# A change to a kernel

A Trainium2 kernel in raw Bass. Each change is traced through the code before it is run; then its result is given, and at the end why.

## The inputs

From the reference program:

~~~python
D_MODEL = 1024
BATCH = 1
SEQ = 512
DEPTH = 2
N_A = DEPTH // 2
N_B = DEPTH - N_A
POOL_WINDOWS = (2, 4, 8, 16)
N_GROUPS = len(POOL_WINDOWS)
GROUP_DIM = D_MODEL // N_GROUPS
N_HEADS = 8
HEAD_DIM = D_MODEL // (2 * N_HEADS)
V_DIM = 2 * HEAD_DIM
QK_WIDTH = N_HEADS * 2 * HEAD_DIM
V_WIDTH = N_HEADS * V_DIM
D_FF = 4 * D_MODEL
N_BUCKETS = 32
MAX_DISTANCE = 128
Q_BLOCK = 128
EPS = 1e-6
kernel_name = "yoco_pool_diffattn_hybrid"
_drawn_inputs = setup_inputs
def setup_inputs(seed: int = 0) -> dict:
    key = jax.random.key(seed)
    ks = jax.random.split(key, 24)
    f = jnp.float32
    nrm = lambda k, shape, sc: jax.random.normal(k, shape, f) * sc
    return {
        "x": nrm(ks[0], (BATCH, SEQ, D_MODEL), 1.0),
        "norm_mix": 1.0 + nrm(ks[1], (DEPTH, D_MODEL), 0.05),
        "norm_mlp": 1.0 + nrm(ks[2], (DEPTH, D_MODEL), 0.05),
        "pool_w": nrm(ks[3], (N_A, N_GROUPS, GROUP_DIM, GROUP_DIM), GROUP_DIM ** -0.5),
        "pool_scale": 1.0 + nrm(ks[4], (N_A, D_MODEL), 0.05),
        "kv_norm": 1.0 + nrm(ks[5], (D_MODEL,), 0.05),
        "w_kv": nrm(ks[6], (D_MODEL, QK_WIDTH + V_WIDTH), D_MODEL ** -0.5),
        "k_norm": 1.0 + nrm(ks[7], (HEAD_DIM,), 0.05),
        "rel_bias": nrm(ks[8], (N_BUCKETS, N_HEADS), 0.5),
        "w_q": nrm(ks[9], (N_B, D_MODEL, QK_WIDTH), D_MODEL ** -0.5),
        "q_norm": 1.0 + nrm(ks[10], (N_B, HEAD_DIM), 0.05),
        "lam_q1": nrm(ks[11], (N_B, HEAD_DIM), 0.1),
        "lam_k1": nrm(ks[12], (N_B, HEAD_DIM), 0.1),
        "lam_q2": nrm(ks[13], (N_B, HEAD_DIM), 0.1),
        "lam_k2": nrm(ks[14], (N_B, HEAD_DIM), 0.1),
        "subln": 1.0 + nrm(ks[15], (N_B, V_DIM), 0.05),
        "w_o": nrm(ks[16], (N_B, V_WIDTH, D_MODEL), V_WIDTH ** -0.5),
        "w_mlp_in": nrm(ks[17], (DEPTH, D_MODEL, D_FF), D_MODEL ** -0.5),
        "w_mlp_out": nrm(ks[18], (DEPTH, D_FF, D_MODEL), D_FF ** -0.5),
    }
def setup_inputs(seed=0):
    import zlib
    import numpy as np
    out = dict(_drawn_inputs(seed))
    spreads = {}
    factors = {'k_norm': 5.429,
     'q_norm': 5.02,
     'lam_k1': 3.189,
     'lam_q2': 3.628,
     'lam_k2': 5.322,
     'subln': 3.271}
    for name, (base, spread) in spreads.items():
        noise = np.random.default_rng([zlib.crc32(name.encode()), seed]).standard_normal(out[name].shape)
        drawn = base * np.exp(spread * noise) if base else spread * noise
        out[name] = __import__('jax').numpy.asarray(drawn.astype(out[name].dtype))
    for name, factor in factors.items():
        out[name] = (out[name] * factor).astype(out[name].dtype)
    return out
~~~

## The kernel

This version passes the check below. Parts that the changes do not touch are left out, as marked.

~~~python
import math
import numpy as np
import concourse.bass as bass
from concourse import mybir
from contextlib import ExitStack
D = 1024
S = 512
P = 128
KC = D // P
TT = S // P
WINDOWS = (2, 4, 8, 16)
G = len(WINDOWS)
GD = D // G
H = 8
HD = D // (2 * H)
FF = 4 * D
NB = 32
MAXD = 128
EPS = 1e-6
LAMBDA_INIT = 0.8 - 0.6 * math.exp(-0.3)
MASKED = -3.0e38
REL = 640
BAND = P + max(WINDOWS) - 1
UNIT = 2048
U_POOL = 0
U_MLP = (1, 53)
U_HEAD = 33
U_WO = 49
UNITS = 85
NF = 2
HALF_CHUNKS = FF // P // 2
C_MIX, C_MLP, C_PSCALE, C_KV, C_QN, C_KN, C_SUB = 0, 16, 32, 40, 48, 49, 50
N_PARAM = 51
def distance_buckets():
    rel = np.arange(S - 1, -1, -1)
    exact = NB // 2
    nf = np.maximum(rel, 1).astype(np.float32)
    large = exact + (np.log(nf / np.float32(exact)) / np.float32(math.log(MAXD / exact)) * np.float32(NB - exact)).astype(np.int32)
    bucket = np.where(rel < exact, rel, np.minimum(large, NB - 1))
    return (np.arange(NB)[:, None] == bucket[None, :]).astype(np.float32)
def pooling_bands():
    bands = np.zeros((P, 2, G, BAND), np.float32)
    for g, w in enumerate(WINDOWS):
        for p in range(P):
            for n in range(p, min(p + w, BAND)):
                bands[p, 0, g, n] = np.float32(1) / np.float32(min(w, n + 1))
                bands[p, 1, g, n] = np.float32(1) / np.float32(w)
            bands[p, :, g, p] -= np.float32(1)
    return bands
def build_program(nc, x, norm_mix, norm_mlp, pool_w, pool_scale, kv_norm, w_kv, k_norm, rel_bias,
# ... lines 51 to 53 left out
    ALU, ACT = mybir.AluOpType, mybir.ActivationFunctionType
    ctx = ExitStack()
    with ctx:
        def sb(name, shape, dt=F32):
            return ctx.enter_context(nc.sbuf_tensor(name, shape, dt))
        def sem(name):
            return ctx.enter_context(nc.semaphore(name))
        xT = sb("xT", [P, KC, S])
        raw = [sb(f"raw{i}", [P, UNIT]) for i in range(2)]
        w_high_buf = [sb(f"w_high{i}", [P, UNIT], F32R) for i in range(2)]
        w_low_buf = [sb(f"w_low{i}", [P, UNIT], F32R) for i in range(2)]
# ... lines 65 to 75 left out
        rel_sb = sb("rel_sb", [NB, H])
        tok_ss = sb("tok_ss", [P, TT])
        tok_root = sb("tok_root", [P, TT])
        tok_rstd = sb("tok_rstd", [P, TT])
        norm_root = sb("norm_root", [P, 2 * TT])
        norm_rstd = sb("norm_rstd", [P, TT])
        lam_dots = sb("lam_dots", [P, 2])
        lam_exps = sb("lam_exps", [P, 2])
        neg_lam = sb("neg_lam", [P, 1])
        wait_cell = sb("wait_cell", [1, TT])
        rstd_bc = sb("rstd_bc", [P, S])[:, :]
        pass_cell = sb("pass_cell", [1, 1])
        table_cell = sb("table_cell", [P, 1])
        row_max = sb("row_max", [P, 8])
        neg_max = sb("neg_max", [P, 8])
        row_sum = sb("row_sum", [P, 8])
        row_inv = sb("row_inv", [P, 8])
        kq_root_buf = sb("kq_root_buf", [P, 16])
        kq_rstd_buf = sb("kq_rstd_buf", [P, 16])
        kq_sum_buf = sb("kq_sum_buf", [P, 16])
        o_sum_buf = sb("o_sum_buf", [P, TT])
        o_root_buf = sb("o_root_buf", [P, TT])
        o_rstd_buf = sb("o_rstd_buf", [P, TT])
        def region(at, n):
            return work[:, at:at + n]
# ... lines 101 to 122 left out
        def p1(i):
            return p1_all[:, P1_AT[i]:P1_AT[i] + P * (i + 1)]
        m_high_buf, m_low_buf = a_high_buf[:, KC:2 * KC, :], a_low_buf[:, KC:2 * KC, :]
        ACT_CHUNKS, DVE_CHUNKS = (4, 5, 6, 7, 0), (1, 2, 3)
# ... lines 127 to 130 left out
        AT_PLACE = [(0, 0), (1, 0), (2, 0), (1, 384)]
        AT_COLS = [512, 512, 256]
        bank = [ctx.enter_context(nc.psum_tensor(f"bank{i}", [P, S], F32)) for i in range(8)]
        O, I = bank[0:4], bank[4:8]
        scratch = nc.dram_tensor("bias_by_distance", (H, P, REL), F32, kind="Internal").ap()
        x_landed = [sem(f"x_landed{i}") for i in range(TT)]
        bands_landed = sem("bands_landed")
        params_landed = sem("params_landed")
        lam_landed = sem("lam_landed")
        bias_in_landed = sem("bias_in_landed")
        w_landed = [sem(f"w_landed{i}") for i in range(2)]
        bias_stored = sem("bias_stored")
        t_landed = sem("t_landed")
        out_stored = sem("out_stored")
        w_high = sem("w_high")
        w_low = sem("w_low")
        half_high = sem("half_high")
        half_low = sem("half_low")
        pool_low = sem("pool_low")
        w_used = sem("w_used")
        consts_ready = sem("consts_ready")
        zeros_ready = sem("zeros_ready")
        const_steps = sem("const_steps")
        params_turned = sem("params_turned")
        params_ready = sem("params_ready")
        bias_done = sem("bias_done")
        bias_rows_ready = sem("bias_rows_ready")
        tok_sq = sem("tok_sq")
        tok_rooted = sem("tok_rooted")
        tok_inverse = sem("tok_inverse")
        h_tok_ready = sem("h_tok_ready")
        h_tok_last = sem("h_tok_last")
# ... lines 163 to 226 left out
        o_ready = sem("o_ready")
        y_turned = sem("y_turned")
        y_copied = [sem(f"y_copied{i}") for i in range(2)]
        y_added = sem("y_added")
        CONST_STEPS = 3
        X_POOL = len(DVE_CHUNKS)
        X_MLP, X_WO = (X_POOL + 8, X_POOL + 32), X_POOL + 24
        H_POOL, H_MLP, H_K, H_Q, H_O = 0, (8, 40), 16, 24, 32
        OUT_MLP, OUT_WO = (0, 18), 12
        NORM_MLP, NORM_KV = (0, 2), 1
        WARM_UP = 8
        POOL_UNITS = [1] + [U_HEAD + 2 + 2 * h for h in range(H)] + [U_WO + 1]
        def landed(u0, i=0):
            count = 16 * (u0 // 2 + 1)
            if u0 % 2 and u0 >= U_WO:
                count += 16 * H + 16
            return count + 16 * i
        def head_landed(n):
            return 16 * (U_HEAD // 2) + 32 * (n + 1)
        pool_v = pool_w[0].rearrange("g (k p) n -> p g k n", p=P)
        wk_v = w_kv.rearrange("(k p) n -> p k n", p=P)
        wq_v = w_q[0].rearrange("(k p) n -> p k n", p=P)
        wo_v = w_o[0].rearrange("(k p) n -> p k n", p=P)
        win_v = [w_mlp_in[l].rearrange("(k p) n -> p k n", p=P) for l in range(2)]
        wout_v = [w_mlp_out[l].rearrange("(k p) n -> p k n", p=P) for l in range(2)]
        def tile3(t, k):
            return t[:, :].rearrange("p (k n) -> p k n", k=k)
        block = ctx.enter_context(nc.Block())
        @block.sync
        def _(sp):
# ... lines 257 to 267 left out
            sp.dma_start(param_rows[50:51, :], subln[0:1, :]).then_inc(params_landed, 16)
            sp.dma_start(raw[0][:, :].rearrange("p (g k n) -> p g k n", g=G, k=GD // P), pool_v).then_inc(w_landed[0], 16)
            sp.dma_start(tile3(raw[1], KC), win_v[0][:, :, 0:2 * P]).then_inc(w_landed[1], 16)
            sp.dma_start(bucket_sb[0:NB, :], bucket_rows).then_inc(bias_in_landed, 16)
            sp.dma_start(rel_sb[:, :], rel_bias).then_inc(bias_in_landed, 16)
            for v, lam in enumerate((lam_q1, lam_k1, lam_q2, lam_k2)):
                sp.dma_start(lam_sb[:, v, :], lam[0:1, :].to_broadcast([P, HD])).then_inc(lam_landed, 16)
            def slot_free(u):
                sp.wait_ge(w_low, u - 1)
            def load_in(l, u, s, column):
                slot_free(u)
                sp.dma_start(tile3(raw[s], KC), win_v[l][:, :, bass.ds(column, 2 * P)]).then_inc(w_landed[s], 16)
            def load_mlp(l):
                for half in range(2):
# ... lines 282 to 299 left out
            with sp.Fori(0, H) as n:
                slot_free(U_HEAD + 2 * n)
                sp.dma_start(tile3(raw[1][:, 0:1024], KC), wk_v[:, :, bass.ds(n * P, P)]).then_inc(w_landed[1], 16)
                sp.dma_start(tile3(raw[1][:, 1024:2048], KC), wq_v[:, :, bass.ds(n * P, P)]).then_inc(w_landed[1], 16)
                slot_free(U_HEAD + 1 + 2 * n)
                sp.dma_start(tile3(raw[0][:, 0:1024], KC), wk_v[:, :, bass.ds(D + n * P, P)]).then_inc(w_landed[0], 16)
            for f in range(NF):
                for q in range(2):
# ... lines 308 to 324 left out
        def _(pool):
            steps = [0]
            def done(instruction):
                steps[0] += 1
                instruction.then_inc(const_steps, 1)
                pool.wait_ge(const_steps, steps[0])
            pool.memset(a_high_buf[:, 0, :].bitcast(F32), 0.0).then_inc(zeros_ready, 1)
            done(pool.memset(ident[:, :], 0.0))
            done(pool.affine_select(out=ident[:, :], in_=ident[:, :], compare_op=ALU.not_equal, fill=1.0, base=0,
                                    pattern=[[-1, P]], channel_multiplier=1))
            done(pool.memset(all_ones[:, :], 1.0))
            pool.memset(eps[:, :], EPS).then_inc(consts_ready, 1)
            def split_low(u):
                pool.wait_ge(w_high, u + 1)
                pool.tensor_tensor(w_low_buf[u % 2][:, :], raw[u % 2][:, :], w_high_buf[u % 2][:, :].bitcast(F32), ALU.subtract)\
                    .then_inc(pool_low, 1)
            def split_low_halves(h, u):
                pool.wait_ge(half_high, h + 1)
                pool.tensor_tensor(w_low_buf[1][:, 0:UNIT // 2], raw[1][:, 0:UNIT // 2], w_high_buf[1][:, 0:UNIT // 2].bitcast(F32),
                                   ALU.subtract).then_inc(half_low, 1)
                pool.wait_ge(half_low, h + 1)
                pool.wait_ge(w_high, u + 1)
                pool.tensor_tensor(w_low_buf[1][:, UNIT // 2:], raw[1][:, UNIT // 2:], w_high_buf[1][:, UNIT // 2:].bitcast(F32),
                                   ALU.subtract).then_inc(pool_low, 1)
            split_low(POOL_UNITS[0])
            pool.wait_ge(bias_rows_ready, 2)
            pool.dma_start(scratch, bias_rows[0:H, :].unsqueeze(1).to_broadcast([H, P, REL])).then_inc(bias_stored, 16)
            pool.wait_ge(bias_stored, 16)
            pool.wait_ge(w_used, U_HEAD)
            for q in (q_hi, q_lo):
                done(pool.memset(q[0][HD:P, :].bitcast(F32), 0.0))
                done(pool.memset(q[1][0:HD, :].bitcast(F32), 0.0))
            for h in range(H):
                if h:
                    pool.wait_ge(s_taken, 8 * h)
                pool.dma_start(bias_tile, bass.AP(tensor=scratch.tensor, offset=h * P * REL + P - 1, ap=[[REL - 1, P], [1, S]]))\
                    .then_inc(t_landed, 16)
                split_low_halves(h, POOL_UNITS[1 + h])
            split_low(POOL_UNITS[1 + H])
        @block.scalar
        def _(act):
            def split_high(u, s, landed_count, cols=UNIT):
                act.wait_ge(w_landed[s], landed_count)
                if not isinstance(u, int) or u >= 2:
                    act.wait_ge(w_used, u - 1)
                act.activation(w_high_buf[s][:, 0:cols], raw[s][:, 0:cols], ACT.Copy).then_inc(w_high, 1)
            def split_high_first(u, landed_count):
                act.wait_ge(w_landed[1], landed_count)
                act.wait_ge(w_used, u - 1)
                act.activation(w_high_buf[1][:, 0:UNIT // 2], raw[1][:, 0:UNIT // 2], ACT.Copy).then_inc(half_high, 1)
            def split_high_rest():
                act.activation(w_high_buf[1][:, UNIT // 2:], raw[1][:, UNIT // 2:], ACT.Copy).then_inc(w_high, 1)
            def input_high(dst, src, gain):
                act.activation(dst, src, ACT.Copy, scale=gain).then_inc(h_high, 1)
            def norm_squares(n, chunks=range(KC)):
                for c in chunks:
                    if c >= 3:
                        act.wait_ge(norm_sum, 7 * n + c - 2)
                    act.activation(ssum if c == 0 else ring[(c - 1) % 2], xT[:, c, :], ACT.Square).then_inc(norm_sq, 1)
            def norm_root_step(n):
                act.wait_ge(norm_stat, n + 1)
                act.activation(norm_root[:, :], O[3][:, 0:2 * TT], ACT.Sqrt, scale=1.0 / D, bias=eps[:, 0:1])\
                   .then_inc(norm_rooted, 1)
            def prep_x(h_base, x_base, dst, gain, chunks=range(KC)):
                for c in chunks:
                    act.wait_ge(x_ready, x_base + c + 1)
                    input_high(dst[:, c, :], xT[:, c, :], params[:, gain + c:gain + c + 1])
            def hidden(c, k):
                for j in range(2):
                    cc, kk = c + j, k + j
                    s = j
                    act.wait_ge(z_taken, cc + 1)
                    if not isinstance(cc, int) or cc >= 2:
                        act.wait_ge(a_low, cc - 1)
                    act.activation(sq_buf[s], relu_buf[s], ACT.Square).then_inc(z_squared, 1)
                    act.wait_ge(z_squared, cc + 1)
                    act.activation(a_high_buf[:, bass.ds(kk, 1), :] if not isinstance(kk, int) else a_high_buf[:, kk, :],
                                   sq_buf[s], ACT.Copy).then_inc(a_high, 1)
            def mlp(l):
                for half in range(2):
                    u0, c0 = U_MLP[l] + 16 * half, 32 * l + 16 * half
                    first = 0
                    if half == 0:
                        split_high(u0 + 1, (u0 + 1) % 2, landed(u0 + 1))
                        norm_squares(NORM_MLP[l], range(0 if l == 0 else 4, KC))
                        split_high(u0 + 2, u0 % 2, landed(u0 + 2))
                        norm_root_step(NORM_MLP[l])
                        hidden(c0, 0)
                        hidden(c0 + 2, 2)
                        first = 1
                    with act.Fori(first, 4) as i:
                        for j in range(2):
                            split_high(u0 + 1 + j + 2 * i, (u0 + 1 + j) % 2, landed(u0 + 1 + j, i))
                            hidden(c0 + 2 * j + 4 * i, 2 * j + 4 * i)
                    for f in range(NF):
                        u = u0 + 8 + 4 * f + 1
                        if l == 1 and half == 1 and f == 0:
                            for q in range(4):
                                split_high(u + q, (u + q) % 2, landed(u + q))
                                if q in (1, 2):
                                    copy_residual(q - 1)
                        elif half == 1 and f == 1:
                            for q in range(3):
                                split_high(u + q, (u + q) % 2, landed(u + q))
                                if l == 0 and q == 0:
                                    prep_x(H_K, X_MLP[0] + 8, h_high_buf, C_KV, range(4))
                                    norm_squares(NORM_KV, range(4))
                            if l == 0:
                                split_high(U_HEAD, 1, head_landed(0))
                        else:
                            with act.Fori(0, 2) as r:
                                for j in range(2):
                                    split_high(u + j + 2 * r, (u + j) % 2, landed(u + j, r))
            act.wait_ge(consts_ready, 1)
            act.activation(tok_root[:, 0:1], eps[:, :], ACT.Sqrt).then_inc(tok_sq, 1)
            for i in range(TT):
                act.wait_ge(x_landed[i], 16)
                act.activation(h_tok[:, i, :], x_tok[:, i, :], ACT.Square, accum_out=tok_ss[:, i:i + 1]).then_inc(tok_sq, 1)
                if i >= TT - 2:
                    tiles = slice(0, TT - 1) if i == TT - 2 else slice(TT - 1, TT)
                    act.wait_ge(tok_sq, i + 2)
                    act.activation(tok_root[:, tiles], tok_ss[:, tiles], ACT.Sqrt, scale=1.0 / D, bias=eps[:, 0:1]).then_inc(tok_rooted, 1)
            act.wait_ge(xt_done, TT)
            for n, c in enumerate(ACT_CHUNKS):
                if n == 1:
                    act.wait_ge(tok_inverse, 2)
                    act.activation(h_tok[:, TT - 1, :], x_tok[:, TT - 1, :], ACT.Copy, scale=tok_rstd[:, TT - 1:TT]).then_inc(h_tok_last, 1)
                if n == 1:
                    act.wait_ge(params_turned, 1)
                    act.activation(params[:, :], I[0][:, 0:N_PARAM], ACT.Copy).then_inc(params_ready, 1)
                act.activation(xT[:, c, :], bank[c][:, :], ACT.Copy).then_inc(xt_copied, 1)
            act.wait_ge(params_ready, 1)
            for c in range(KC):
# ... lines 458 to 463 left out
                if c == 6:
                    act.wait_ge(bias_done, 1)
                    act.activation(bias_rows[0:H, 0:S], O[0][0:H, :], ACT.Copy).then_inc(bias_rows_ready, 1)
            act.wait_ge(lam_dot, 2)
            act.activation(lam_exps[:, :], lam_dots[:, :], ACT.Exp).then_inc(lam_exp, 1)
            prep_x(H_MLP[0], X_POOL, h_high_buf, C_MLP)
            mlp(0)
            def project(n):
                for b, dst in enumerate((ksq, qsq)):
                    act.wait_ge(kq_raw_turned, 2 * n + 1 + b)
                    act.activation(dst, I[b][:, :], ACT.Square).then_inc(kq_sq, 1)
            def kq_roots(n):
                act.wait_ge(kq_sum, 2 * n + 2)
                act.activation(kq_root_buf[:, :], kq_sum_buf[:, :], ACT.Sqrt, scale=1.0 / HD, bias=eps[:, 0:1]).then_inc(kq_rooted, 1)
            def kq_highs(n):
                act.wait_ge(kn_ready, n + 1)
                act.activation(k_hi, kf, ACT.Copy).then_inc(kq_high, 1)
                act.wait_ge(qn_ready, n + 1)
                for c in range(2):
                    r = slice(c * HD, (c + 1) * HD)
                    act.activation(q_hi[c][r, :], qf[r, :], ACT.Copy, scale=qk_gain[r, 0:1]).then_inc(kq_high, 1)
            def v_highs(n):
                act.wait_ge(v_turned, n + 1)
                act.activation(v_hi, I[2][:, :], ACT.Copy).then_inc(v_high, 1)
            def bring_table(f):
                act.activation(table_cell[:, :], eps[:, :], f).then_inc(table_in, 1)
            def exps(h, tiles=range(TT)):
                for i in tiles:
                    if i == 1:
                        v_highs(h)
                    act.wait_ge(max_ready, 4 * h + i + 1)
                    for c in range(2):
                        t = p1(i) if c == 0 else p2_ring[i % 2][:, 0:P * (i + 1)]
                        act.activation(t, t, ACT.Exp, bias=neg_max[:, 2 * i + c:2 * i + c + 1],
                                       accum_out=row_sum[:, 2 * i + c:2 * i + c + 1]).then_inc(exp_done, 1)
            def at_highs(h):
                act.wait_ge(at_done, h + 1)
                for b in range(3):
                    act.activation(a_high_buf[:, 12 + b, 0:AT_COLS[b]], O[b][:, 0:AT_COLS[b]], ACT.Copy).then_inc(at_high, 1)
            def o_squares(m, b):
                act.wait_ge(o_raw_turned, m + 1)
                act.activation(osq, b[:, :], ACT.Square).then_inc(o_sq, 1)
            def o_roots(m):
                act.wait_ge(o_sum, m + 1)
                act.activation(o_root_buf[:, :], o_sum_buf[:, :], ACT.Sqrt, scale=0.5 / HD, bias=eps[:, 0:1]).then_inc(o_rooted, 1)
            def o_copies(h):
                act.wait_ge(pv_done, h + 1)
                act.activation(of, O[3][:, :], ACT.Copy).then_inc(o_copied, 1)
            def o_high(k):
                act.wait_ge(o_ready, k + 1)
                input_high(w_o_high[:, k, :], o_all[:, k, :], sub_gain[:, 0:1])
# ... lines 515 to 528 left out
            kq_highs(0)
            def head(h, first):
                exps(h)
                if not first:
# ... lines 533 to 574 left out
            def copy_residual(f):
                for i in (0, 2):
                    act.wait_ge(y_turned, 4 * f + i + 1)
                    act.activation(out_sb[:, i, f * S:(f + 1) * S], I[i][:, :], ACT.Copy).then_inc(y_copied[0], 1)
            mlp(1)
        @block.vector
        def _(dve):
            def f32(t):
                return t.bitcast(F32)
            def split_low(u, s, cols=UNIT):
                dve.wait_ge(w_high, u + 1)
                dve.tensor_tensor(w_low_buf[s][:, 0:cols], raw[s][:, 0:cols], f32(w_high_buf[s][:, 0:cols]), ALU.subtract)\
                   .then_inc(w_low, 1)
            def pass_low(n):
                dve.wait_ge(pool_low, n + 1)
                dve.memset(pass_cell[:, :], 0.0).then_inc(w_low, 1)
            def input_low(dst, src, gain, high):
                dve.scalar_tensor_tensor(dst, src, gain, f32(high), ALU.mult, ALU.subtract).then_inc(h_low, 1)
            def prep_x(h_base, hi, lo, gain, chunks=range(KC)):
                for c in chunks:
                    dve.wait_ge(h_high, h_base + c + 1)
                    input_low(lo[:, c, :], xT[:, c, :], params[:, gain + c:gain + c + 1], hi[:, c, :])
            def norm_sums(n, chunks=range(1, KC)):
                for c in chunks:
                    dve.wait_ge(norm_sq, 8 * n + c + 1)
                    if c > 1:
                        dve.wait_ge(norm_sum, 7 * n + c - 1)
                    dve.tensor_tensor(ssum, ssum, ring[(c - 1) % 2], ALU.add).then_inc(norm_sum, 1)
            def norm_invert(n):
                dve.wait_ge(norm_rooted, n + 1)
                dve.reciprocal(norm_rstd[:, :], norm_root[:, :].rearrange("p (i b) -> p i b", b=2)[:, :, 0]).then_inc(norm_inverse, 1)
                dve.wait_ge(norm_inverse, n + 1)
                dve.tensor_copy(rexp.rearrange("p (i n) -> p i n", i=TT), norm_rstd[:, :].unsqueeze(2).to_broadcast([P, TT, P]))\
                   .then_inc(norm_spread, 1)
            def norm_keep(n):
                dve.wait_ge(norm_turned, n + 1)
                dve.tensor_copy(rstd_bc, O[2][:, :]).then_inc(rstd_ready, 1)
                dve.wait_ge(rstd_ready, n + 1)
            def hidden(u, n_in, c, k, odd):
                for j in range(2):
                    cc, kk = c + j, k + j
                    if j == 0:
                        dve.wait_ge(in_first, n_in + 1)
                    else:
                        dve.wait_ge(w_used, u + 1)
                    if not isinstance(cc, int) or cc >= 2:
                        dve.wait_ge(z_squared, cc - 1)
                    dve.scalar_tensor_tensor(relu_buf[j], I[2 * odd + j][:, :], 0.0, rstd_bc, ALU.max, ALU.mult)\
                       .then_inc(z_taken, 1)
                    dve.wait_ge(a_high, cc + 1)
                    hi = a_high_buf[:, kk, :] if isinstance(kk, int) else a_high_buf[:, bass.ds(kk, 1), :]
                    lo = a_low_buf[:, kk, :] if isinstance(kk, int) else a_low_buf[:, bass.ds(kk, 1), :]
                    dve.tensor_tensor(lo, sq_buf[j], f32(hi), ALU.subtract).then_inc(a_low, 1)
            def mlp(l):
                for half in range(2):
                    u0, c0 = U_MLP[l] + 16 * half, 32 * l + 16 * half
                    n0 = 16 * l + 8 * half
                    first = 0
                    if half == 0:
                        split_low(u0 + 1, (u0 + 1) % 2)
                        norm_sums(NORM_MLP[l], range(1 if l == 0 else 4, KC))
                        split_low(u0 + 2, u0 % 2)
                        norm_invert(NORM_MLP[l])
                        norm_keep(NORM_MLP[l])
                        hidden(u0, n0, c0, 0, 0)
                        hidden(u0 + 1, n0 + 1, c0 + 2, 2, 1)
                        first = 1
                    with dve.Fori(first, 4) as i:
                        for j in range(2):
                            split_low(u0 + 1 + j + 2 * i, (u0 + 1 + j) % 2)
                            hidden(u0 + j + 2 * i, n0 + j + 2 * i, c0 + 2 * j + 4 * i, 2 * j + 4 * i, j)
                    for f in range(NF):
                        last_phase = l == 1 and half == 1 and f == 1
                        if last_phase:
                            for q in range(3):
                                split_low(u0 + 13 + q, (u0 + 13 + q) % 2)
                        elif l == 1 and half == 1:
                            for q in range(4):
                                split_low(u0 + 9 + q, (u0 + 9 + q) % 2)
                                if q in (1, 2):
                                    copy_residual(q - 1)
                        elif half == 1 and f == 1:
                            for q in range(4):
                                split_low(u0 + 13 + q, (u0 + 13 + q) % 2)
                                if q == 0:
                                    dve.wait_ge(x_ready, X_MLP[0] + 12)
                                    prep_x(H_K, h_high_buf, h_low_buf, C_KV, range(4))
                                    norm_sums(NORM_KV, range(1, 4))
                        else:
                            with dve.Fori(0, 2) as r:
                                for j in range(2):
                                    u = u0 + 8 + 4 * f + 1 + j
                                    split_low(u + 2 * r, u % 2)
                        for m in range(4):
                            if m < 3:
                                dve.wait_ge(out_done, OUT_MLP[l] + 6 * half + 3 * f + m + 1)
                            else:
                                dve.wait_ge(w_used, u0 + 8 + 4 * f + 4)
                            if l == 1 and half == 1:
                                if m % 2 == 0:
                                    dve.wait_ge(y_copied[0], 2 * f + m // 2 + 1)
                                y = out_sb[:, m, f * S:(f + 1) * S]
                                dve.tensor_tensor(y, y, O[m][:, :], ALU.add).then_inc(y_added, 1)
                            else:
                                dve.tensor_tensor(xT[:, 4 * f + m, :], xT[:, 4 * f + m, :], O[m][:, :], ALU.add).then_inc(x_ready, 1)
            def copy_residual(f):
                for i in (1, 3):
                    dve.wait_ge(y_turned, 4 * f + i + 1)
                    dve.tensor_copy(out_sb[:, i, f * S:(f + 1) * S], I[i][:, :]).then_inc(y_copied[1], 1)
# ... lines 684 to 687 left out
            for i in range(TT - 1):
                if i == TT - 2:
                    dve.wait_ge(tok_rooted, 2)
                    dve.reciprocal(tok_rstd[:, TT - 1:TT], tok_root[:, TT - 1:TT]).then_inc(tok_inverse, 1)
                dve.tensor_scalar(h_tok[:, i, :], x_tok[:, i, :], tok_rstd[:, i:i + 1], None, ALU.mult).then_inc(h_tok_ready, 1)
            dve.wait_ge(xt_done, TT)
            for c in DVE_CHUNKS:
                dve.tensor_copy(xT[:, c, :], bank[c][:, :]).then_inc(x_ready, 1)
            dve.wait_ge(params_ready, 1)
            for c in range(KC):
# ... lines 698 to 701 left out
                if c == 4:
                    dve.wait_ge(lam_landed, 64)
                    for b in range(2):
                        dve.tensor_tensor_reduce(out=lam_junk, in0=lam_sb[:, 2 * b, :], in1=lam_sb[:, 2 * b + 1, :], scale=1.0,
                                                 scalar=0.0, op0=ALU.mult, op1=ALU.add, accum_out=lam_dots[:, b:b + 1]).then_inc(lam_dot, 1)
                        dve.wait_ge(lam_dot, b + 1)
            pass_low(0)
            dve.tensor_scalar(qk_gain[:, :], params[:, C_QN:C_QN + 1], params[:, C_KN:C_KN + 1], HD ** -0.5, ALU.mult, ALU.mult)
            dve.tensor_scalar(sub_gain[:, :], params[:, C_SUB:C_SUB + 1], 1.0 - LAMBDA_INIT, None, ALU.mult).then_inc(params_ready, 1)
            dve.wait_ge(xt_copied, len(ACT_CHUNKS))
            for c in range(KC + 1):
                if c < KC:
# ... lines 714 to 717 left out
                    dve.scalar_tensor_tensor(xT[:, c, :], O[c % 4][:, :], params[:, C_PSCALE + c:C_PSCALE + c + 1], xT[:, c, :],
                                             ALU.mult, ALU.add).then_inc(x_ready, 1)
                if c >= 1:
                    dve.wait_ge(x_ready, X_POOL + c)
                    dve.wait_ge(h_high, H_MLP[0] + c)
                    input_low(h_low_buf[:, c - 1, :], xT[:, c - 1, :], params[:, C_MLP + c - 1:C_MLP + c], h_high_buf[:, c - 1, :])
            dve.wait_ge(lam_exp, 1)
            dve.tensor_scalar(neg_lam[:, :], lam_exps[:, 1:2], lam_exps[:, 0:1], -LAMBDA_INIT, ALU.subtract, ALU.add).then_inc(lam_ready, 1)
            mlp(0)
            def take_k(n):
                dve.wait_ge(k_proj, n + 1)
                dve.tensor_tensor(kf, I[0][:, :], rstd_bc, ALU.mult).then_inc(kf_ready, 1)
            def take_q(n):
                dve.wait_ge(w_used, U_HEAD + 1 + 2 * n)
                dve.tensor_tensor(qf, I[1][:, :], rstd_bc, ALU.mult).then_inc(qf_ready, 1)
            def take_v(n):
                dve.wait_ge(w_used, U_HEAD + 2 + 2 * n)
                dve.tensor_tensor(vf, I[2][:, :], rstd_bc, ALU.mult).then_inc(vf_ready, 1)
            def kq_sums(n):
                for b, src in enumerate((ksq, qsq)):
                    dve.wait_ge(kq_sq, 2 * n + 1 + b)
                    dve.tensor_reduce(kq_sum_buf[:, 8 * b:8 * b + 8], src.rearrange("p (g d) -> p g d", d=HD), mybir.AxisListType.X, ALU.add)\
                       .then_inc(kq_sum, 1)
            def o_sums(m):
                dve.wait_ge(o_sq, m + 1)
                dve.tensor_reduce(o_sum_buf[:, :], osq.rearrange("p (i d) -> p i d", i=TT), mybir.AxisListType.X, ALU.add).then_inc(o_sum, 1)
            def kq_inverses(n):
                dve.wait_ge(kq_rooted, n + 1)
                dve.reciprocal(kq_rstd_buf[:, :], kq_root_buf[:, :]).then_inc(kq_inverse, 1)
                dve.wait_ge(kq_inverse, n + 1)
                for b, (dst, s) in enumerate(((ksq, k_spread), (qsq, q_spread))):
                    dve.tensor_copy(dst.rearrange("p (g d) -> p g d", d=HD),
                                    kq_rstd_buf[:, 8 * b:8 * b + 8].unsqueeze(2).to_broadcast([P, 8, HD])).then_inc(s, 1)
            def kq_norms(n):
                dve.wait_ge(k_turned, n + 1)
                dve.tensor_tensor(kf, kf, I[0][:, :], ALU.mult).then_inc(kn_ready, 1)
                dve.wait_ge(q_turned, n + 1)
                dve.tensor_tensor(qf, qf, I[1][:, :], ALU.mult).then_inc(qn_ready, 1)
            def kq_lows(n):
                dve.wait_ge(kq_high, 3 * n + 1)
                dve.tensor_tensor(k_lo, kf, f32(k_hi), ALU.subtract).then_inc(kq_low, 1)
                for c in range(2):
                    r = slice(c * HD, (c + 1) * HD)
                    dve.wait_ge(kq_high, 3 * n + 2 + c)
                    dve.scalar_tensor_tensor(q_lo[c][r, :], qf[r, :], qk_gain[r, 0:1], f32(q_hi[c][r, :]),
                                             ALU.mult, ALU.subtract).then_inc(kq_low, 1)
            def v_lows(n):
                dve.wait_ge(v_high, n + 1)
                dve.tensor_tensor(v_lo, I[2][:, :], f32(v_hi), ALU.subtract).then_inc(v_low, 1)
            def scores(h, i):
# ... lines 768 to 777 left out
                dve.wait_ge(s_taken, 8 * h + 2 * i + 2)
                dve.tensor_scalar(neg_max[:, 2 * i:2 * i + 2], row_max[:, 2 * i:2 * i + 2], -1.0, None, ALU.mult).then_inc(max_ready, 1)
            def combine(h, i):
                t2 = p2_ring[i % 2][:, 0:P * (i + 1)]
                dve.wait_ge(exp_done, 8 * h + 2 * i + 2)
                dve.reciprocal(row_inv[:, 2 * i:2 * i + 2], row_sum[:, 2 * i:2 * i + 2]).then_inc(inv_ready, 1)
                dve.wait_ge(inv_ready, 4 * h + i + 1)
                dve.tensor_scalar(t2, t2, row_inv[:, 2 * i + 1:2 * i + 2], neg_lam[:, 0:1], ALU.mult, ALU.mult).then_inc(second_scaled, 1)
                dve.wait_ge(second_scaled, 4 * h + i + 1)
                dve.scalar_tensor_tensor(p1(i), p1(i), row_inv[:, 2 * i:2 * i + 1], t2, ALU.mult, ALU.add).then_inc(a_ready, 1)
            def at_lows(h):
                for b in range(3):
                    dve.wait_ge(at_high, 3 * h + b + 1)
                    dve.tensor_tensor(a_low_buf[:, 12 + b, 0:AT_COLS[b]], O[b][:, 0:AT_COLS[b]],
                                      f32(a_high_buf[:, 12 + b, 0:AT_COLS[b]]), ALU.subtract).then_inc(at_low, 1)
            def o_inverses(m):
                dve.wait_ge(o_rooted, m + 1)
                dve.reciprocal(o_rstd_buf[:, :], o_root_buf[:, :]).then_inc(o_inverse, 1)
                dve.wait_ge(o_inverse, m + 1)
                dve.tensor_copy(osq.rearrange("p (i n) -> p i n", i=TT), o_rstd_buf[:, :].unsqueeze(2).to_broadcast([P, TT, P]))\
                   .then_inc(o_spread, 1)
            def o_norm(m, b):
                dve.wait_ge(o_turned, m + 1)
                dst = o_all[:, m, :] if isinstance(m, int) else o_all[:, bass.ds(m, 1), :]
                dve.tensor_tensor(dst, of, b[:, :], ALU.mult).then_inc(o_ready, 1)
            def o_low(k):
                dve.wait_ge(h_high, H_O + k + 1)
                input_low(w_o_low[:, k, :], o_all[:, k, :], sub_gain[:, 0:1], w_o_high[:, k, :])
# ... lines 806 to 902 left out
            def product(acc, w_hi, w_lo, m_hi, m_lo, start, stop):
                pe.matmul(acc, w_hi, m_hi, start=start, stop=False)
                pe.matmul(acc, w_hi, m_lo, start=False, stop=False)
                return pe.matmul(acc, w_lo, m_hi, start=False, stop=stop)
            def column(s, at):
                return w_high_buf[s][:, at:at + P], w_low_buf[s][:, at:at + P]
            def norm_stats(n):
                pe.wait_ge(norm_sum, 7 * (n + 1))
                for i in range(TT):
                    last = pe.matmul(O[3][:, 2 * i:2 * i + 2], ssum[:, i * P:(i + 1) * P], all_ones[:, :], start=True, stop=True)
                last.then_inc(norm_stat, 1)
            def norm_turn(n):
                pe.wait_ge(norm_spread, n + 1)
                for i in range(TT):
                    last = pe.transpose(O[2][:, i * P:(i + 1) * P], rexp[:, i * P:(i + 1) * P], ident[:, :])
                last.then_inc(norm_turned, 1)
# ... lines 919 to 963 left out
                    def ready(k):
                        pe.wait_ge(a_low, c0 + k + 1)
                    def inputs(k):
                        return a_high_buf[:, k, :], a_low_buf[:, k, :]
                    for f in range(NF):
                        def x_wait(m):
                            if l == 1 and half == 1 and f == 1:
                                pe.wait_ge(y_added, m + 1)
                            else:
                                pe.wait_ge(x_ready, X_MLP[l] + 8 * half + 4 * f + m + 1 - 4)
# ... lines 974 to 978 left out
            def turn_stream(f):
                pe.wait_ge(x_ready, X_MLP[1] + 8)
                pe.wait_ge(z_taken, 4 * HALF_CHUNKS)
                for i in range(TT):
                    if f:
                        pe.wait_ge(y_copied[i % 2], i // 2 + 1)
                    for m in range(4):
                        last = pe.transpose(I[i][:, m * P:(m + 1) * P], xT[:, 4 * f + m, i * P:(i + 1) * P], ident[:, :])
                    last.then_inc(y_turned, 1)
# ... lines 988 to 1033 left out
            def project(u, s, at, acc, hi, lo, done, chunks=range(KC), ready=None):
                for kc in chunks:
                    if ready is not None:
                        pe.wait_ge(h_low, ready + kc + 1)
                    w_hi, w_lo = column(s, at + kc * P)
                    last = product(acc[:, :], w_hi, w_lo, hi[:, kc, :], lo[:, kc, :], kc == 0, kc == KC - 1)
                if done is not None:
                    last.then_inc(done, 1)
            def turn_raw(n):
                turn(kf, I[0], kf_ready, n, kq_raw_turned)
                turn(qf, I[1], qf_ready, n, kq_raw_turned)
            def turn(src, b, ready, n, done):
                pe.wait_ge(ready, n + 1)
                for i in range(TT):
                    last = pe.transpose(b[:, i * P:(i + 1) * P], src[:, i * P:(i + 1) * P], ident[:, :])
                last.then_inc(done, 1)
# ... lines 1050 to 1065 left out
            def turn_probs(h):
                pe.wait_ge(s_taken, 8 * h + 8)
                for i in range(TT):
                    pe.wait_ge(a_ready, 4 * h + i + 1)
                    for j in range(i + 1):
                        b, at = AT_PLACE[j]
                        at += (i - j) * P
                        last = pe.transpose(O[b][:, at:at + P], p1(i)[:, j * P:(j + 1) * P], ident[:, :])
                last.then_inc(at_done, 1)
            def values(h):
                pe.wait_ge(at_low, 3 * h + 3)
                for j in range(TT):
                    b, at = AT_PLACE[j]
                    n = S - j * P
                    last = product(O[3][:, j * P:S], v_hi[:, j * P:(j + 1) * P], v_lo[:, j * P:(j + 1) * P],
                                   a_high_buf[:, 12 + b, at:at + n], a_low_buf[:, 12 + b, at:at + n], j == 0, j == TT - 1)
                last.then_inc(pv_done, 1)
# ... lines 1083 to 1159 left out
_INS = ["x", "norm_mix", "norm_mlp", "pool_w", "pool_scale", "kv_norm", "w_kv", "k_norm", "rel_bias", "w_q", "q_norm",
        "lam_q1", "lam_k1", "lam_q2", "lam_k2", "subln", "w_o", "w_mlp_in", "w_mlp_out"]
def kernel(**inputs):
    import concourse.bacc as bacc
    from concourse.bass_utils import run_bass_kernel_spmd
    nc = bacc.Bacc("TRN2", target_bir_lowering=False, num_devices=1)
    arrays = {name: np.ascontiguousarray(inputs[name]) for name in _INS}
    arrays["bucket_rows"] = distance_buckets()
    arrays["bands"] = pooling_bands()
    args = [nc.dram_tensor(f"in_{n}_dram", a.shape, mybir.dt.from_np(a.dtype), kind="ExternalInput").ap() for n, a in arrays.items()]
    out = nc.dram_tensor("out_0_dram", (1, S, D), mybir.dt.float32, kind="ExternalOutput").ap()
    build_program(nc, *args, out)
    r = run_bass_kernel_spmd(nc, [{f"in_{n}_dram": a for n, a in arrays.items()}], core_ids=[0])
    return r.results[0]["out_0_dram"]
~~~

## The check

Each version is built for the chip and then run in the instruction-level simulator with its race detector on. The run must end, and the outputs must be finite and agree with the reference within bounds. A version can fail by a data race, a semaphore race, a deadlock, NaN or inf, wrong values, a read of memory that it has not written, or a refusal by the build. The simulator fills memory that was never written with NaN and refuses most reads of bytes that still belong to an earlier tile.

## Change 1, to the kernel above

~~~diff
--- before.py
+++ after.py
@@ -147,6 +147,8 @@
         half_high = sem("half_high")
         half_low = sem("half_low")
         pool_low = sem("pool_low")
+        neg_high = sem("neg_high")
+        low_added = sem("low_added")
         w_used = sem("w_used")
         consts_ready = sem("consts_ready")
         zeros_ready = sem("zeros_ready")
@@ -236,6 +238,12 @@
         NORM_MLP, NORM_KV = (0, 2), 1
         WARM_UP = 8
         POOL_UNITS = [1] + [U_HEAD + 2 + 2 * h for h in range(H)] + [U_WO + 1]
+        def out_index(u):
+            for l in range(2):
+                d = u - U_MLP[l]
+                if 0 <= d < 32 and d % 16 >= 8:
+                    return 16 * l + 8 * (d // 16) + d % 16 - 8
+            return None
         def landed(u0, i=0):
             count = 16 * (u0 // 2 + 1)
             if u0 % 2 and u0 >= U_WO:
@@ -350,6 +358,13 @@
             pool.wait_ge(bias_rows_ready, 2)
             pool.dma_start(scratch, bias_rows[0:H, :].unsqueeze(1).to_broadcast([H, P, REL])).then_inc(bias_stored, 16)
             pool.wait_ge(bias_stored, 16)
+            def add_lows(l):
+                for half in range(2):
+                    for q in range(8):
+                        u = U_MLP[l] + 16 * half + 8 + q
+                        pool.wait_ge(neg_high, out_index(u) + 1)
+                        pool.dma_start(w_low_buf[u % 2][:, :], raw[u % 2][:, :], accum_op=ALU.add).then_inc(low_added, 16)
+            add_lows(0)
             pool.wait_ge(w_used, U_HEAD)
             for q in (q_hi, q_lo):
                 done(pool.memset(q[0][HD:P, :].bitcast(F32), 0.0))
@@ -361,6 +376,7 @@
                     .then_inc(t_landed, 16)
                 split_low_halves(h, POOL_UNITS[1 + h])
             split_low(POOL_UNITS[1 + H])
+            add_lows(1)
         @block.scalar
         def _(act):
             def split_high(u, s, landed_count, cols=UNIT):
@@ -368,6 +384,10 @@
                 if not isinstance(u, int) or u >= 2:
                     act.wait_ge(w_used, u - 1)
                 act.activation(w_high_buf[s][:, 0:cols], raw[s][:, 0:cols], ACT.Copy).then_inc(w_high, 1)
+            def split_unit(u):
+                split_high(u, u % 2, landed(u))
+                if out_index(u) is not None:
+                    act.activation(w_low_buf[u % 2][:, :], raw[u % 2][:, :], ACT.Copy, scale=-1.0).then_inc(neg_high, 1)
             def split_high_first(u, landed_count):
                 act.wait_ge(w_landed[1], landed_count)
                 act.wait_ge(w_used, u - 1)
@@ -412,29 +432,31 @@
                         hidden(c0, 0)
                         hidden(c0 + 2, 2)
                         first = 1
-                    with act.Fori(first, 4) as i:
+                    with act.Fori(first, 3) as i:
                         for j in range(2):
                             split_high(u0 + 1 + j + 2 * i, (u0 + 1 + j) % 2, landed(u0 + 1 + j, i))
                             hidden(c0 + 2 * j + 4 * i, 2 * j + 4 * i)
+                    for j in range(2):
+                        split_unit(u0 + 7 + j)
+                        hidden(c0 + 2 * j + 12, 2 * j + 12)
                     for f in range(NF):
                         u = u0 + 8 + 4 * f + 1
                         if l == 1 and half == 1 and f == 0:
                             for q in range(4):
-                                split_high(u + q, (u + q) % 2, landed(u + q))
+                                split_unit(u + q)
                                 if q in (1, 2):
                                     copy_residual(q - 1)
                         elif half == 1 and f == 1:
                             for q in range(3):
-                                split_high(u + q, (u + q) % 2, landed(u + q))
+                                split_unit(u + q)
                                 if l == 0 and q == 0:
                                     prep_x(H_K, X_MLP[0] + 8, h_high_buf, C_KV, range(4))
                                     norm_squares(NORM_KV, range(4))
                             if l == 0:
                                 split_high(U_HEAD, 1, head_landed(0))
                         else:
-                            with act.Fori(0, 2) as r:
-                                for j in range(2):
-                                    split_high(u + j + 2 * r, (u + j) % 2, landed(u + j, r))
+                            for q in range(4):
+                                split_unit(u + q)
             act.wait_ge(consts_ready, 1)
             act.activation(tok_root[:, 0:1], eps[:, :], ACT.Sqrt).then_inc(tok_sq, 1)
             for i in range(TT):
@@ -585,6 +607,13 @@
                 dve.wait_ge(w_high, u + 1)
                 dve.tensor_tensor(w_low_buf[s][:, 0:cols], raw[s][:, 0:cols], f32(w_high_buf[s][:, 0:cols]), ALU.subtract)\
                    .then_inc(w_low, 1)
+            def low_unit(u):
+                n = out_index(u)
+                if n is None:
+                    split_low(u, u % 2)
+                else:
+                    dve.wait_ge(low_added, 16 * (n + 1))
+                    dve.memset(pass_cell[:, :], 0.0).then_inc(w_low, 1)
             def pass_low(n):
                 dve.wait_ge(pool_low, n + 1)
                 dve.memset(pass_cell[:, :], 0.0).then_inc(w_low, 1)
@@ -639,32 +668,33 @@
                         hidden(u0, n0, c0, 0, 0)
                         hidden(u0 + 1, n0 + 1, c0 + 2, 2, 1)
                         first = 1
-                    with dve.Fori(first, 4) as i:
+                    with dve.Fori(first, 3) as i:
                         for j in range(2):
                             split_low(u0 + 1 + j + 2 * i, (u0 + 1 + j) % 2)
                             hidden(u0 + j + 2 * i, n0 + j + 2 * i, c0 + 2 * j + 4 * i, 2 * j + 4 * i, j)
+                    for j in range(2):
+                        low_unit(u0 + 7 + j)
+                        hidden(u0 + j + 6, n0 + j + 6, c0 + 2 * j + 12, 2 * j + 12, j)
                     for f in range(NF):
                         last_phase = l == 1 and half == 1 and f == 1
                         if last_phase:
                             for q in range(3):
-                                split_low(u0 + 13 + q, (u0 + 13 + q) % 2)
+                                low_unit(u0 + 13 + q)
                         elif l == 1 and half == 1:
                             for q in range(4):
-                                split_low(u0 + 9 + q, (u0 + 9 + q) % 2)
+                                low_unit(u0 + 9 + q)
                                 if q in (1, 2):
                                     copy_residual(q - 1)
                         elif half == 1 and f == 1:
                             for q in range(4):
-                                split_low(u0 + 13 + q, (u0 + 13 + q) % 2)
+                                low_unit(u0 + 13 + q)
                                 if q == 0:
                                     dve.wait_ge(x_ready, X_MLP[0] + 12)
                                     prep_x(H_K, h_high_buf, h_low_buf, C_KV, range(4))
                                     norm_sums(NORM_KV, range(1, 4))
                         else:
-                            with dve.Fori(0, 2) as r:
-                                for j in range(2):
-                                    u = u0 + 8 + 4 * f + 1 + j
-                                    split_low(u + 2 * r, u % 2)
+                            for q in range(4):
+                                low_unit(u0 + 9 + 4 * f + q)
                         for m in range(4):
                             if m < 3:
                                 dve.wait_ge(out_done, OUT_MLP[l] + 6 * half + 3 * f + m + 1)
~~~

### Trace

1. The diff, hunk by hunk.
 - Semaphores: adds `neg_high` and `low_added`, one of each.
 - `out_index(u)`: maps the out-projection units of both MLPs to 0..31.
 - Pool: `add_lows(0)` goes after `bias_stored`, and `add_lows(1)` after the last `split_low`. Each issues 16 accumulating DMAs from `raw[u % 2]` into `w_low_buf[u % 2]`.
 - ACT: `split_unit` adds a Copy with scale -1.0 from `raw` into `w_low_buf`. The in-loop shrinks to `Fori(first, 3)` with its last trip unrolled. The out loops are unrolled.
 - DVE: `low_unit` replaces the subtraction by a wait on `low_added` and a memset of `pass_cell` that increments `w_low`. The loops are unrolled in the same way.

2. Do the index maps of the three engines agree? For l=0, half 0, u0=1. ACT runs `Fori(1, 3)`, i=1,2, for units 4,5,6,7 (u0+1+j+2i). The tail gives u0+7=8 (d=7, None) and u0+8=9 (d=8, index 0).
 - f=0 gives units 10..13, indices 1..4. f=1 gives 14..17: indices 5,6,7, then d=16 for unit 17, which is None.
 - Half 1, u0=17: the loop covers 18..23, the tail 24 (None) and 25 (index 8). f=0 gives 26..29, and the three-trip branch gives 30,31,32, the last being index 15.
 - l=1 starts at 53: unit 61 has index 16 and unit 84 index 31.
 - Pool walks units 9..16, 25..32, 61..68, 77..84, thus indices 0..31 in order. DVE takes the same units. Unit 33 has d=32, so DVE still runs `split_low(33, 1)`, against ACT's plain `split_high(U_HEAD, 1, ...)`. The counts match.

3. Do the unrolled `hidden` calls keep their arguments? At i=3 the old code passed u0+j+6, n0+j+6, c0+2j+12, 2j+12 and parity j. The tails pass exactly these. `landed(u0+1+j, i)` adds 16i, and `landed(u0+1+j+6)` adds 48 through u//2 at i=3. The parity correction for odd units at or above 49 applies to both forms. The counts are equal.

4. Is the arithmetic right? ACT writes the float32r rounding of -raw, which is minus the high part if rounding is symmetric in sign. The DMA adds raw, leaving raw - high. The sizes are [128, 2048] on both sides. The Trainium skill's DMA page allows both accumulation and casts (a float32r destination counts as one) only when GpSimd issues them, and `pool.dma_start` is on that path. It does not say whether the two may be combined in one transfer, so a build refusal cannot be settled here. No destination element is named twice in one DMA.

5. Does ACT's new write to `w_low_buf` overtake a PE read of the previous tenant? For u=10, `split_high` first waits `w_used >= 9`, so units 0..8 have been used, unit 8 being the previous tenant of slot 0. The negative copy follows on the same in-order engine. No overwrite comes too early.

6. Is raw reloaded while the accumulating DMA reads it? `slot_free(u)` waits `w_low >= u - 1`. For the load of unit 11 into slot 1, `w_low >= 10` includes unit 9's memset, issued after `low_added >= 16`. This protects raw, provided that the `low_added` wait really means that unit 9's DMA has finished.

7. Does the high half reach PE? DVE no longer waits `w_high` for out units. The chain is the ACT high copy, then the ACT negative copy with `neg_high`, the pool DMA, `low_added`, and the DVE memset with `w_low`. ACT is a strict FIFO, so `neg_high` comes after the high copy. PE's own wait lines for out units are partly left out.

8. Can a cycle of waits form? Pool enters `add_lows(0)` after `bias_stored`. ACT produces the bias rows before `mlp(0)`, and no DVE step before unit 9 waits on pool beyond `pool_low` 1. Pool's former next wait, `w_used >= 33`, comes after unit 32, so its 16 DMAs must precede that anyway. `add_lows(1)` begins after unit 50's `split_low`, before unit 61. No cycle appears in the printed lines.

9. Does `low_added >= 16 * (n + 1)` identify DMA n? Take n=0 (unit 9) and n=1 (unit 10).
 - DMA 0 is issued at `neg_high >= 1`. Pool then waits only `neg_high >= 2`; no line makes it wait `low_added >= 16`.
 - ACT supplies the second `neg_high` in `split_unit(10)`. It needs unit 10's load and `w_used >= 9`, so PE has finished units 0..8.
 - The load of unit 10 needs `w_low >= 9`, that is units 0..8 again. Unit 9's low part is in neither condition.
 - So DMA 1 may be issued and in flight while DMA 0 is still running.
 Both DMAs add to `low_added`. DVE's first wait is for 16, and some increments of DMA 1 can make up for missing ones of DMA 0.

10. Does another mechanism order the two DMAs? Both are issued from Pool. The skill's DMA page says that each transfer finishes on up to 16 engines independently, that two DMAs in flight sharing one semaphore can satisfy a wait before the first has landed, and that the same queue does not order them. It asks for one semaphore per in-flight slot. `w_landed` follows that rule with one semaphore per slot; `low_added` is single. Its warning about accumulation on the same bytes does not apply, since the slots differ.

11. How far does the overlap reach? A middle trip, n=4 and n=5 (units 13 and 14): `split_unit(14)` needs `w_used >= 13`, units 0..12, again without unit 13. DMA n+2 is safe: it needs `w_used` to include unit u, which follows DMA n. The last pair, units 83 and 84, has `w_used >= 83`, units 0..82, so the gap remains. Between halves, units 16 and 25 are far apart and ordered. Thus within each run of eight units each adjacent pair shares the semaphore unordered.

12. Is the gap excused by timing? PE's work on unit 8 probably outlasts much of DMA 0, so finite values may well come out. Ordering by duration is not a wait, though, and a detector that follows ordering edges would report the pair. If passed early, DVE's increment would release PE onto an unfinished `w_low_buf[1]` and SP onto `raw[1]`. That data race is a consequence of the semaphore ambiguity.

13. Weighing: indices, counts, slot reuse and the wait graph hold. Not closed is the shared `low_added`: DMAs n and n+1 have no completion order while DVE waits for the intermediate value 16(n+1). It is first met at units 9 and 10. The forecast is a semaphore race report. The alternatives are a detector that accepts same-queue DMAs as ordered, giving a pass, and a builder refusal of the float32r accumulate.

Verdict before the run: it fails with a semaphore race (chance of passing: 24 in 100).

### Result

The version failed with a semaphore race.

~~~text
SemaphoreRace: Pool (I-516) increments semaphore 119:low_added from 32 to 48 and is not ordered after DVE (I-1880)'s wait for it >= 32, which can be met by Pool (I-514) (incremented it to 32) and also by this update: on hardware the wait may pass after either.
~~~

## Trying a fix

Steps 9 and 11 found it: units 10 and 11 here, DMA I-514 reaching 32, I-516 reaching 48, DVE I-1880 waiting for 32. Pool's DMA for `u` must follow DVE's step for `u - 1`; waiting for `w_low >= u` supplies that at all 32 DMAs.

~~~diff
--- before.py
+++ after.py
@@ -364,4 +364,5 @@
                         u = U_MLP[l] + 16 * half + 8 + q
                         pool.wait_ge(neg_high, out_index(u) + 1)
+                        pool.wait_ge(w_low, u)
                         pool.dma_start(w_low_buf[u % 2][:, :], raw[u % 2][:, :], accum_op=ALU.add).then_inc(low_added, 16)
             add_lows(0)
~~~

Each `low_added` increment now follows DVE's wait for the previous count, and successive writes of `pass_cell` become ordered too. DVE reaches `w_low` of `u` without needing DMA `u`, so no cycle shows in the printed lines. The remaining risk is the values: the accumulation into a float32r destination may round or cast differently, a fault the race could have hidden. A pass is more likely. Chance of passing: 77 in 100.

The patched version passed the check.

The pass confirms that the shared count is no longer ambiguous and that float32r accumulation builds and agrees; the patched version was not run on a chip. The wait cures the fault but adds more order than needed: neighbouring accumulating DMAs, on different slots, can no longer overlap. One `low_added` per slot, as `w_landed` has, should keep that and an unambiguous count by step 11's argument for DMA n+2, but would not by itself order the successive writes of `pass_cell`. Following DVE's step was not the only order that serves the count: a Pool wait for the previous DMA's own `low_added` count would also order the increments. Whether the `pass_cell` order was needed is untested.

## Why change 1 failed

The Trainium skill's DMA page gives the rule: one semaphore per in-flight slot, since neighbours' partial increments can fill a count. Before the change DVE made these low parts itself, and each subtraction raised `w_low` on its own completion. A chip could be harmed: an early pass releases PE onto an unfinished `w_low_buf[0]` and SP onto `raw[0]`.

The trace in hindsight. The forecast of a semaphore race was right. Steps 9 and 10 decided it by the true mechanism, but on the wrong first pair.

Step 9, "So DMA 1 may be issued and in flight while DMA 0 is still running": the two conditions that it names are read correctly, but a third was missed. Between `split_unit(9)` and `split_unit(10)` ACT runs `hidden(c0 + 2 * j + 12, 2 * j + 12)`, whose `z_taken` wait is met by DVE only after `low_unit(9)`. DMAs 0 and 1 are ordered.

Step 11, "each adjacent pair shares the semaphore unordered": the first pair of each of the four runs of eight units is ordered in the same way. So are units 30 and 31: after `split_unit(30)`, ACT's `norm_squares(NORM_KV, range(4))` waits for a `norm_sum` that DVE raises after `low_unit(30)`. For units 79 and 80, and 80 and 81, ACT's `copy_residual` waits for `y_turned` in between; whether that orders them depends on where PE calls `turn_stream`, which is left out.

Step 12, "an unfinished `w_low_buf[1]`": this belongs to the pair of units 9 and 10, which is ordered and would not be reported; the reported wait is unit 10's, on slot 0.

Step 13, "first met at units 9 and 10": units 10 and 11.

Step 4's doubt about the build is settled for this check: the patched version keeps that DMA and passes. That PE waits for `w_low` on these units, which steps 7 and 11 and the harm told above assume, rests on lines left out.

To carry over. When several DMAs count on one semaphore and a consumer waits for less than their total, check for each such wait that every DMA it does not count is ordered after the wait, or after the increments which the wait counted. Include waits in other work that the engines run between the two DMAs.
